# A change to a kernel

A Trainium2 kernel in raw Bass. Each change is traced through the code before it is run; then its result is given, and at the end why.

## The inputs

From the reference program:

~~~python
D_MODEL = 1024
BATCH = 1
SEQ = 256
DEPTH = 1
HEAD_DIM = 64
N_HEADS_MOBA = 8
N_HEADS_RWKV = 8
W_MOBA = N_HEADS_MOBA * HEAD_DIM
W_RWKV = N_HEADS_RWKV * HEAD_DIM
MOBA_BLOCK = 256
MOBA_TOPK = 3
Q_CHUNK = 32
NUM_BUCKETS = 32
MAX_DISTANCE = 1024
D_FF = 2816
DECAY_LORA = 64
AAA_LORA = 64
GATE_LORA = 160
RMS_EPS = 1e-6
GN_EPS = HEAD_DIM * 1e-5
IN_COLS = 3 * W_MOBA + 3 * W_RWKV + 2 * D_MODEL
kernel_name = "hybrid_moba_rwkv7_macaron"
_drawn_inputs = setup_inputs
def setup_inputs(seed: int = 0) -> dict:
    key = jax.random.key(seed)
    ks = iter(jax.random.split(key, 48))
    L, D = DEPTH, D_MODEL
    nrm = lambda shape, s: s * jax.random.normal(next(ks), shape, jnp.float32)
    uni = lambda shape, lo, hi: jax.random.uniform(next(ks), shape, jnp.float32, lo, hi)
    return {
        "x": jax.random.normal(next(ks), (BATCH, SEQ, D), jnp.float32),
        "rel_bias": nrm((NUM_BUCKETS, N_HEADS_MOBA), 0.1),
        "norm_ffn1": 1.0 + nrm((L, D), 0.05),
        "ffn1_gate": _dense(next(ks), (L, D, D_FF), D),
        "ffn1_up": _dense(next(ks), (L, D, D_FF), D),
        "ffn1_down": _dense(next(ks), (L, D_FF, D), D_FF),
        "norm_mix": 1.0 + nrm((L, D), 0.05),
        "w_in": _dense(next(ks), (L, D, IN_COLS), D),
        "mix_rkv": uni((L, 3, W_RWKV), 0.0, 1.0),
        "mix_wag": uni((L, 3, D), 0.0, 1.0),
        "w_lora_a": _dense(next(ks), (L, D, DECAY_LORA), D),
        "w_lora_b": _dense(next(ks), (L, DECAY_LORA, W_RWKV), DECAY_LORA, 0.1),
        "w0": uni((L, W_RWKV), -6.5, -1.5),
        "a_lora_a": _dense(next(ks), (L, D, AAA_LORA), D),
        "a_lora_b": _dense(next(ks), (L, AAA_LORA, W_RWKV), AAA_LORA, 0.1),
        "a0": nrm((L, W_RWKV), 0.1),
        "g_lora_a": _dense(next(ks), (L, D, GATE_LORA), D),
        "g_lora_b": _dense(next(ks), (L, GATE_LORA, W_RWKV), GATE_LORA),
        "k_k": 0.85 + nrm((L, W_RWKV), 0.05),
        "k_a": 1.0 + nrm((L, W_RWKV), 0.05),
        "r_k": nrm((L, N_HEADS_RWKV, HEAD_DIM), 0.1),
        "ln_x_w": 1.0 + nrm((L, W_RWKV), 0.05),
        "ln_x_b": nrm((L, W_RWKV), 0.02),
        "proj_a": _dense(next(ks), (L, W_MOBA, D), W_MOBA),
        "proj_b": _dense(next(ks), (L, W_RWKV, D), W_RWKV),
        "w_out": _dense(next(ks), (L, D, D), D),
        "norm_ffn2": 1.0 + nrm((L, D), 0.05),
        "ffn2_gate": _dense(next(ks), (L, D, D_FF), D),
        "ffn2_up": _dense(next(ks), (L, D, D_FF), D),
        "ffn2_down": _dense(next(ks), (L, D_FF, D), D_FF),
        "norm_final": 1.0 + nrm((D,), 0.05),
    }
def setup_inputs(seed=0):
    import zlib
    import numpy as np
    out = dict(_drawn_inputs(seed))
    spreads = {}
    factors = {'rel_bias': 6.669,
     'w_lora_a': 8.0,
     'w_lora_b': 8.0,
     'a_lora_a': 4.762,
     'a_lora_b': 4.783,
     'a0': 4.563,
     'k_k': 5.559,
     'k_a': 3.994,
     'ln_x_w': 4.118,
     'ln_x_b': 8.0,
     'norm_ffn2': 2.935}
    for name, (base, spread) in spreads.items():
        noise = np.random.default_rng([zlib.crc32(name.encode()), seed]).standard_normal(out[name].shape)
        drawn = base * np.exp(spread * noise) if base else spread * noise
        out[name] = __import__('jax').numpy.asarray(drawn.astype(out[name].dtype))
    for name, factor in factors.items():
        out[name] = (out[name] * factor).astype(out[name].dtype)
    return out
~~~

## The kernel

This version passes the check below. Parts that the changes do not touch are left out, as marked.

~~~python
from contextlib import ExitStack
import concourse.bass as bass
from concourse import mybir
import numpy as np
F32 = mybir.dt.float32
F32R = mybir.dt.float32r
ALU = mybir.AluOpType
ACT = mybir.ActivationFunctionType
P = 128
T = 256
D = 1024
KD = D // P
# ... lines 13 to 15 left out
H = 8
HD = 64
WM = H * HD
HT = WM // P
C = 64
NCH = T // C
# ... lines 22 to 24 left out
GN_EPS = HD * 1e-5
# ... lines 26 to 28 left out
EXP_HALF = float(np.exp(-0.5))
# ... lines 30 to 40 left out
VECS = {}
for _name, _cols in (("norm_ffn1", KD), ("norm_mix", KD), ("norm_ffn2", KD), ("norm_final", KD),
                     ("mix_wag", 3 * KD), ("mix_rkv", 3 * HT), ("w0", HT), ("a0", HT), ("k_k", HT),
# ... lines 44 to 53 stand in the diff
def shape_constants():
# ... lines 55 to 73 stand in the diff
    exact = NB // 2
    large = exact + (np.log(np.maximum(n, exact).astype(np.float32) / np.float32(exact))
                     / np.float32(np.log(MAXD / exact)) * np.float32(NB - exact)).astype(np.int32)
    bucket = np.where(n < exact, n, np.minimum(large, NB - 1))
    c[:NB, C_HOT:C_HOT + 384] = np.arange(NB)[:, None] == bucket[None, :]
    c[:H, C_NEG:C_NEG + 384] = np.where(dist < 0, NEG, 0.0)[None, :]
# ... lines 80 to 91 left out
ab_ready v_ready kc_ready
s_done logits negmax exp_done prob_ready pt_done pt_ready pv_done ya_hi ya_lo
vt_done vt_ready tok_done tok_ready
pair_done pair_ready n_ready g2_ready t2_done
u_done iu_ready tt_done level_done t2_ready inv_ready invT_ready
x1_done as_done as_ready rh_done rh_ready phi_done phi_ready st_done st_ready
y_done y_ready gmean gdiff gsq gvar gstd gscale gspread yb_ready yb_hi yb_lo
proj_a pa_hi pa_lo merged m_hi m_lo x_mix
final_T final_copied final_copied_act out_stored
""".split()
def trunk(nc, A, consts, out):
    bias_dram = nc.dram_tensor("bias_rows", (H, 384), F32, kind="Internal").ap()
    with ExitStack() as ctx:
        def sb(name, shape, dt=F32, scope=ctx):
            return scope.enter_context(nc.sbuf_tensor(name, shape, dt))
        sg = {n: ctx.enter_context(nc.semaphore(n)) for n in SIGNALS}
        w_landed = [ctx.enter_context(nc.semaphore(f"w_landed{i}")) for i in range(2)]
        bank = [ctx.enter_context(nc.psum_tensor(f"bank{i}", [P, 512], F32)) for i in range(8)]
# ... lines 110 to 113 left out
        cst = sb("cst", [P, C_ALL])
# ... lines 115 to 118 left out
        bias_sb = sb("bias_sb", [H, 384])
        idle = sb("idle", [P, 2])
        def mat(name):
            return cst[:, CCOL[name]:CCOL[name] + P]
        ident, flip = mat("ident"), mat("flip")
        rstd2 = rstd[:, 0:T].unsqueeze(1).to_broadcast([P, 2, T])
        def v(name, i):
            return vec[:, VECS[name][0] + i:VECS[name][0] + i + 1]
        with ExitStack() as sc:
# ... lines 128 to 137 left out
            rel = sb("rel", [NB, H], scope=sc)
        with ExitStack() as mix:
            def mb(name, shape, dt=F32, scope=mix):
                return sb(name, shape, dt, scope)
# ... lines 142 to 149 left out
            aa = mb("aa", [P, HT, T])
            AR = mb("AR", [P, 2, HT, T])
            kt = mb("kt", [P, HT, T])
# ... lines 153 to 157 left out
            inv_run = dec[:, :, 1:C + 1]
            dpc = one[:, :, 0:C]
            bc, kc = kkn, tmp
            xa0, xa1 = gates[:, 0:KD], gates[:, KD:2 * KD]
            diff = AR[:, :, :, :].rearrange("p a j t -> p (a j) t")
            run_t = run[:, :, 1:C + 1]
            run_before = run[:, :, 0:C]
            run_end = run[:, :, C:C + 1]
            with ExitStack() as sc:
# ... lines 167 to 177 left out
                flat = aa[:].rearrange("p j t -> p (j t)")
# ... lines 179 to 185 left out
                idec = mb("idec", [P, HT * NCH, C + 1], scope=sc)
            with ExitStack() as sc:
                bias_w = mb("bias_w", [P, H, T], scope=sc)
                bias = mb("bias", [P, H, T], scope=sc)
                lg = mb("lg", [P, 2, 3 * P], scope=sc)
                pt = mb("pt", [P, 2, 3 * P], scope=sc)
                stat = mb("stat", [P, H, 8], scope=sc)
            with ExitStack() as sc:
# ... lines 194 to 210 stand in the diff
                pa = mb("pa", [P, 2, 2, T], scope=sc)
                mg = mb("mg", [P, KD, T], scope=sc)
# ... lines 213 to 218 stand in the diff
        gate_w = [A["ffn1_gate"][0].rearrange("(c p) f -> p c f", p=P),
                  A["ffn2_gate"][0].rearrange("(c p) f -> p c f", p=P)]
        up_w = [A["ffn1_up"][0].rearrange("(c p) f -> p c f", p=P),
# ... lines 222 to 230 left out
        def vector_rows(engine, name, signal):
            (at, cols), src = VECS[name], A[name]
            flat = {1: "d -> d", 2: "l d -> (l d)", 3: "l a d -> (l a d)"}[len(src.shape)]
            src = (src if len(src.shape) == 1 else src.rearrange(flat)).rearrange("(c p) -> c p", p=P)
            engine.dma_start(vec_rows[at:at + cols, :], src).then_inc(signal, 16)
        block = ctx.enter_context(nc.Block())
        @block.sync
        def _(sp):
            def load(n, half, slot, src, kts=KD, first=0):
                if not isinstance(n, int) or n >= 2:
                    sp.wait_ge(sg["lo_ready"], n - 1)
                sp.dma_start(raw[slot][:, first:first + kts], src).then_inc(w_landed[slot], 16)
            xs = A["x"][0].rearrange("(j p) d -> p j d", p=P)
            sp.dma_start(cst[:, 0:P], consts[:, 0:P]).then_inc(sg["ident_in"], 16)
# ... lines 245 to 247 left out
            for f, base, down in FFN:
                load(base, base // 2, 0, gate_w[f][:, :, 0:W])
                if f == 0:
                    sp.dma_start(cst[:, P:C_ALL], consts[:, P:C_ALL]).then_inc(sg["const_in"], 16)
# ... lines 252 to 296 left out
        def _(pool):
            def squares(q, signal, first, step, pairs=4):
                for c in range(pairs):
# ... lines 300 to 305 left out
                    else:
# ... lines 307 to 309 left out
                        nc.gpsimd.tensor_tensor(sqsum[:], sqsum[:], sq[:], ALU.add).then_inc(sg["sq_sum"], 1)
# ... lines 311 to 331 left out
            def mixed(which, dst, signal):
# ... lines 333 to 336 left out
                nc.gpsimd.tensor_tensor(dst, dst, h_m[:, :, 1:T + 1], ALU.add).then_inc(signal, 1)
# ... lines 338 to 342 left out
            pool.dma_start(bias_w[:], bass.AP(bias_dram.tensor, 0, [[1, P], [384, H], [1, T]])).then_inc(sg["bias_in"], 16)
# ... lines 344 to 346 left out
        def _(act):
# ... lines 348 to 354 left out
            def rms_root(q, cols=slice(0, T + 2)):
                act.wait_ge(sg["mean_sq"], q + 1)
                nc.scalar.activation(rstd[:, cols], bank[4][:, cols], ACT.Sqrt,
                                     bias=cst[:, C_EPS:C_EPS + 1]).then_inc(sg["rms_ready"], 1)
# ... lines 359 to 463 left out
            for q in range(4):
# ... lines 465 to 467 left out
                arr = (vt, None, bct, kct)[q]
                dst = AX[:, 0, :, 0:HD] if arr is None else arr[:, 0].rearrange("p (h n) -> p h n", n=HD)
                nc.scalar.activation(dst, bank[0][:].rearrange("p (h n) -> p h n", n=HD),
                                     ACT.Copy).then_inc(sg["vt_ready"], 1)
            def norm_square(J):
                ts = slice(J * P, (J + 1) * P)
                act.wait_ge(sg["gdiff"], J + 1)
                nc.scalar.activation(tmp[:, :, ts], yy[:, :, ts], ACT.Square).then_inc(sg["gsq"], 1)
            def norm_root(J):
                act.wait_ge(sg["gvar"], J + 1)
                nc.scalar.activation(gs[:, 0:H], bank[NORM_BANKS[J][1]][:, 0:H], ACT.Sqrt,
                                     bias=cst[:, C_EPS + 1:C_EPS + 2]).then_inc(sg["gstd"], 1)
            for J in range(2):
# ... lines 481 to 487 stand in the diff
                for lev in range(5):
                    if J and lev == 2:
                        norm_root(0)
# ... lines 491 to 497 stand in the diff
                    nc.scalar.activation(AS[:, 4 * g:4 * g + 4], bank[2 + g][:].rearrange("p (h n) -> p h n", n=P),
                                         ACT.Copy).then_inc(sg["as_ready"], 1)
                if J == 0:
                    hi_at(N_PROJ + 1)
                    act.wait_ge(sg["mix_taken"], 20)
                    for i in range(8):
                        gate = gates[:, 2 * i:2 * i + 2]
                        nc.scalar.activation(gate, gate, ACT.Sigmoid).then_inc(sg["gate_sigmoid"], 1)
                act.wait_ge(sg["y_done"], J + 1)
                for b in range(2):
                    nc.scalar.activation(yy[64 * b:64 * b + 64, :, J * P:(J + 1) * P],
                                         bank[b][64 * b:64 * b + 64, :].rearrange("p (j t) -> p j t", t=P),
                                         ACT.Copy).then_inc(sg["y_ready"], 1)
            for J in range(2):
                if J:
                    norm_square(1)
                    norm_root(1)
                act.wait_ge(sg["yb_ready"], J + 1)
                nc.scalar.activation(ybhi[:, :, J * P:(J + 1) * P], kt[:, :, J * P:(J + 1) * P],
                                     ACT.Copy).then_inc(sg["yb_hi"], 1)
# ... lines 518 to 554 left out
        def _(dve):
# ... lines 556 to 644 left out
            nc.vector.tensor_tensor(bias_sb[:], bank[6][0:H, 0:384], cst[0:H, C_NEG:C_NEG + 384],
                                    ALU.add).then_inc(sg["bias_row_sb"], 1)
# ... lines 647 to 653 left out
            def take(c):
                dve.wait_ge(sg["multiplied"], N_RKV + c + 1)
                src = bank[c % 2][:].rearrange("p (m t) -> p m t", m=2)
# ... lines 657 to 663 left out
                else:
                    dst = (rkv[:, 2 * c:2 * c + 2, 1:T + 1] if c < 6 else qk[:, 2 * (c - 6):2 * (c - 6) + 2] if c < 10
# ... lines 666 to 668 left out
            def shift_mix(which, dst, chunk):
                dve.wait_ge(sg["mix_taken"], chunk)
                src = rkv[:, which * HT:(which + 1) * HT]
# ... lines 672 to 679 left out
            def logits(i):
# ... lines 681 to 685 left out
                nc.vector.tensor_tensor(lg[:, i % 2, 0:2 * P], s[:, 0:2 * P], bias[:, i, 0:2 * P],
                                        ALU.add).then_inc(sg["logits"], 1)
                nc.vector.tensor_tensor(lg[:, i % 2, 2 * P:3 * P], s[:, 2 * P:3 * P], bias[:, i, P:2 * P],
                                        ALU.add).then_inc(sg["logits"], 1)
# ... lines 690 to 708 left out
            for c in range(20):
                take(c)
                if 11 <= c < 11 + H:
# ... lines 712 to 714 left out
                if c == 2:
                    dve.wait_ge(sg["h_diff"], 1)
                    for i in range(KD):
                        nc.vector.scalar_tensor_tensor(out=xa1[:, i], in0=diff[:, i], scalar=v("mix_wag", KD + i),
                                                       in1=h_m1[:, i], op0=ALU.mult,
                                                       op1=ALU.add).then_inc(sg["xa_ready"], 1)
# ... lines 721 to 730 left out
                if c == 6:
                    dve.wait_ge(sg["decay_ready"], 2)
                    dve.wait_ge(sg["pads_zero"], 5)
                    link(nc.vector.tensor_tensor_scan(run[:].rearrange("p a b -> p (a b)"),
                                                      dec[:].rearrange("p a b -> p (a b)"),
                                                      one[:].rearrange("p a b -> p (a b)"), 0.0,
                                                      ALU.mult, ALU.add))
                    link(nc.vector.tensor_tensor_scan(dec[:].rearrange("p a b -> p (a b)"),
                                                      idec[:].rearrange("p a b -> p (a b)"),
                                                      one[:].rearrange("p a b -> p (a b)"), 0.0,
                                                      ALU.mult, ALU.add))
                    dve.wait_ge(sg["a_ready"], HT)
                    for j in range(HT):
                        last = nc.vector.tensor_scalar(kt[:, j], aa[:, j], 1.0, v("k_a", j), ALU.subtract, ALU.mult)
                    link(last)
                    link(nc.vector.scalar_tensor_tensor(out=k[:], in0=kt[:], scalar=1.0, in1=k[:],
                                                        op0=ALU.add, op1=ALU.mult))
                if c == 7:
                    nc.vector.tensor_tensor(view(kt), view(k), inv_run, ALU.mult)
# ... lines 750 to 756 stand in the diff
                        last = nc.vector.scalar_tensor_tensor(out=r[:, j], in0=r[:, j], scalar=v("r_k", j), in1=k[:, j],
                                                              op0=ALU.mult, op1=ALU.mult)
                    last.then_inc(sg["rkk_ready"], 1)
                if c == 9:
# ... lines 761 to 763 left out
                    nc.vector.tensor_copy(wide(tmp), ks[:, 16:32].unsqueeze(2).to_broadcast([P, 16, HD]))\
                        .then_inc(sg["kk_inv"], 1)
                    dve.wait_ge(sg["rkk_sum"], 1)
                    nc.vector.tensor_copy(wide(r), bank[6][:, 0:16].unsqueeze(2).to_broadcast([P, 16, HD]))\
# ... lines 768 to 777 left out
                if c == 11:
                    dve.wait_ge(sg["kk_scaled"], 2)
                    link(nc.vector.tensor_tensor(aa[:], kkn[:], aa[:], ALU.mult))
                if c == 12:
                    link(nc.vector.tensor_tensor(view(aa), view(aa), inv_run, ALU.mult))
                    nc.vector.scalar_tensor_tensor(out=AR[:, 0].rearrange("p j (q c) -> p (j q) c", c=C),
                                                   in0=view(kkn), scalar=-1.0, in1=run_before,
                                                   op0=ALU.mult, op1=ALU.mult).then_inc(sg["ab_ready"], 1)
                if c == 13:
                    dve.wait_ge(sg["ab_ready"], 2)
                    nc.vector.tensor_tensor(view(bc), view(aa), run_end.to_broadcast([P, HT * NCH, C]),
                                            ALU.mult).then_inc(sg["kc_ready"], 1)
                    nc.vector.tensor_tensor(view(kc), view(kt), run_end.to_broadcast([P, HT * NCH, C]),
                                            ALU.mult).then_inc(sg["kc_ready"], 1)
                if c == 15:
                    dve.wait_ge(sg["bonus_done"], 2)
                    for j in range(HT):
                        last = nc.vector.tensor_scalar(k[:, j], k[:, j], v("ln_x_b", j), None, ALU.add)
# ... lines 796 to 798 left out
            for q in range(4):
                if q == 1:
                    dve.wait_ge(sg["ya_hi"], 4)
                    nc.vector.tensor_tensor(yalo[:, 3], bank[5][:, 0:T], yahi[:, 3].bitcast(F32),
                                            ALU.subtract).then_inc(sg["ya_lo"], 1)
                dve.wait_ge(sg["vt_done"], 2 * q + 2)
# ... lines 805 to 811 stand in the diff
                nc.vector.tensor_tensor(yy[:, :, ts], yy[:, :, ts],
                                        bank[NORM_BANKS[J][0]][:].rearrange("p (j t) -> p j t", j=HT),
                                        ALU.subtract).then_inc(sg["gdiff"], 1)
            def norm_scale(J):
                dve.wait_ge(sg["gstd"], J + 1)
                link(nc.vector.reciprocal(gs[:, H:2 * H], gs[:, 0:H]))
                nc.vector.tensor_copy(gx[:].rearrange("p j (a n) -> p (j a) n", a=2),
                                      gs[:, H:2 * H].unsqueeze(2).to_broadcast([P, H, HD])).then_inc(sg["gscale"], 1)
            def norm_apply(J):
                ts = slice(J * P, (J + 1) * P)
                dve.wait_ge(sg["gspread"], J + 1)
                link(nc.vector.tensor_tensor(yy[:, :, ts], yy[:, :, ts],
                                             bank[NORM_BANKS[J][0]][:].rearrange("p (j t) -> p j t", j=HT), ALU.mult))
                dve.wait_ge(sg["bonus_done"], 3)
                for j in range(HT):
                    last = nc.vector.scalar_tensor_tensor(out=yy[:, j, ts], in0=yy[:, j, ts], scalar=v("ln_x_w", j),
                                                          in1=k[:, j, ts], op0=ALU.mult, op1=ALU.add)
                link(last)
# ... lines 830 to 854 stand in the diff
                    if J and lev == 3:
                        norm_scale(0)
# ... lines 857 to 869 stand in the diff
                    .then_inc(sg["tok_ready"], 1)
                if J:
                    norm_apply(0)
                dve.wait_ge(sg["rh_done"], J + 1)
                rs = AR[:, 1, :, J * P:(J + 1) * P]
                nc.vector.tensor_tensor(rs, bank[5][:].rearrange("p (j t) -> p j t", t=P), rs, ALU.add)\
                    .then_inc(sg["rh_ready"], 1)
                if J == 0:
                    lo(N_PROJ + 1, 1)
                dve.wait_ge(sg["phi_done"], J + 1)
                for c in range(2):
                    src = bank[6 + c][:].rearrange("p (a j n) -> p a j n", a=2, j=HT)
                    ends = dpc.rearrange("p (j q) n -> p j q n", q=NCH)[:, :, 2 * J + c]
                    nc.vector.tensor_tensor(phi[:, c, 0], src[:, 0], ends, ALU.add)
                    last = nc.vector.tensor_copy(phi[:, c, 1], src[:, 1])
                    if J == 0 and c == 0:
                        nc.vector.tensor_copy(state[:, 1], src[:, 1])
                last.then_inc(sg["phi_ready"], 1)
                dve.wait_ge(sg["phi_ready"], J + 1)
                for c in range(2):
                    q = 2 * J + c
                    if 1 <= q <= 2:
                        dve.wait_ge(sg["st_done"], q)
                        for b in range(2):
                            bs = slice(64 * b, 64 * b + 64)
                            nc.vector.tensor_tensor(state[bs, q + 1], phi[bs, c, 1],
                                                    bank[2 + b][bs, 0:HT * C].rearrange("p (j n) -> p j n", n=C),
                                                    ALU.add).then_inc(sg["st_ready"], 1)
            norm_centre(1)
            norm_scale(1)
            for J in range(2):
                if J:
                    norm_apply(1)
                dve.wait_ge(sg["yb_hi"], J + 1)
                ts = slice(J * P, (J + 1) * P)
                nc.vector.tensor_tensor(yblo[:, :, ts], kt[:, :, ts], ybhi[:, :, ts].bitcast(F32),
                                        ALU.subtract).then_inc(sg["yb_lo"], 1)
# ... lines 907 to 922 left out
            for c in range(4):
# ... lines 924 to 928 left out
                nc.vector.tensor_tensor(mg[:, 2 * c:2 * c + 2], mg[:, 2 * c:2 * c + 2], pa[:, c % 2],
                                        ALU.add).then_inc(sg["merged"], 1)
# ... lines 931 to 939 left out
            for c in range(4):
                dve.wait_ge(sg["multiplied"], N_OUT + c + 1)
                nc.vector.tensor_tensor(x[:, 2 * c:2 * c + 2], x[:, 2 * c:2 * c + 2], bank2(4 + c % 2),
                                        ALU.add).then_inc(sg["x_mix"], 1)
# ... lines 944 to 958 left out
        def _(pe):
            mm = nc.tensor.matmul
            def part(dst, lhsT, rhs, start=False):
                return mm(dst, lhsT, rhs, start=start, stop=True, skip_group_check=True)
# ... lines 963 to 990 left out
            def ffn(f, base, down, q):
# ... lines 992 to 998 left out
                if f == 0:
                    pe.wait_ge(sg["vec_in"], 16 * len(VECS))
                    nc.tensor.transpose(bank[5][:, 0:NVEC], vec_rows[:], ident[0:NVEC, 0:NVEC]).then_inc(sg["vecT"], 1)
# ... lines 1002 to 1032 left out
            nc.tensor.transpose(bank[7][:, 0:KD], vec_rows[0:KD], ident[0:KD, 0:KD]).then_inc(sg["gain1_T"], 1)
# ... lines 1034 to 1091 left out
            for j in range(HT):
                dst = bank[4 + j // 2][:, (j % 2) * T:(j % 2 + 1) * T]
# ... lines 1094 to 1098 left out
            def attend(i):
                if i < H:
                    j, bs = i // 2, slice(64 * (i % 2), 64 * (i % 2) + 64)
# ... lines 1102 to 1109 left out
                if 1 <= i <= H:
# ... lines 1111 to 1117 left out
                    nc.tensor.transpose(b[:, 2 * P:3 * P], lg[:, h % 2, P:2 * P], ident).then_inc(sg["pt_done"], 1)
                if i >= 2:
                    h = i - 2
                    j, bs = h // 2, slice(64 * (h % 2), 64 * (h % 2) + 64)
# ... lines 1122 to 1130 left out
            for c in range(10, 12):
                pe.wait_ge(sg["lo_ready"], N_RKV + c + 1)
                pe.wait_ge(sg["mix_taken"], c - 1)
                for j in range(2):
                    ts = slice(j * P, (j + 1) * P)
                    dst = bank[c % 2][:, j * T:(j + 1) * T]
# ... lines 1137 to 1149 left out
                for q in range(2 * (c - 10), 2 * (c - 10) + 2):
                    last = mm(bank[4 + q % 2][:], flip, bias_w[:, 2 * q:2 * q + 2], start=True, stop=True)
# ... lines 1152 to 1157 left out
            for q in range(4):
                if q == 1:
                    attend(9)
                for J in range(2):
# ... lines 1162 to 1165 left out
                    for j in range(HT):
                        src = (vv[:, j], AR[:, 0, j], bc[:, j], kc[:, j])[q]
                        last = nc.tensor.transpose(bank[J][:, j * P:(j + 1) * P], src[:, J * P:(J + 1) * P], ident)
                    last.then_inc(sg["vt_done"], 1)
            def norm_mean(J):
                pe.wait_ge(sg["y_ready"], 2 * J + 2)
                mm(bank[NORM_BANKS[J][0]][:], mat("head_mean"), yy[:, :, J * P:(J + 1) * P], start=True,
                   stop=True).then_inc(sg["gmean"], 1)
            def norm_var(J):
                pe.wait_ge(sg["gsq"], J + 1)
                for j in range(HT):
                    last = part(bank[NORM_BANKS[J][1]][:, 2 * j:2 * j + 2], tmp[:, j, J * P:(J + 1) * P],
                                mat("head_mean")[:, 0:P:HD], j == 0)
                last.then_inc(sg["gvar"], 1)
            def norm_spread(J):
                pe.wait_ge(sg["gscale"], J + 1)
# ... lines 1182 to 1239 stand in the diff
                        norm_spread(0)
                pe.wait_ge(sg["tok_ready"], 5 + J)
# ... lines 1242 to 1254 stand in the diff
                    for c in range(2):
                        cs = slice(64 * c, 64 * c + 64)
                        part(bank[6 + c][bs, j * C:(j + 1) * C], AS[cs, h, 0:HD], bct[cs, J, hc], j == 0)
                for h in range(H):
                    j, bs, hc = h // 2, slice(64 * (h % 2), 64 * (h % 2) + 64), slice(h * HD, (h + 1) * HD)
                    for c in range(2):
                        cs = slice(64 * c, 64 * c + 64)
                        psi = bank[6 + c][bs, (HT + j) * C:(HT + j + 1) * C]
                        part(psi, bct[cs, J, hc], AS[cs, h, HD:P])
                        last = part(psi, kct[cs, J, hc], vt[cs, J, hc])
# ... lines 1265 to 1275 stand in the diff
                    q = 2 * J + c
                    if q == 0:
                        continue
                    if q >= 2:
                        pe.wait_ge(sg["st_ready"], 2 * (q - 1))
                    if q < NCH - 1:
                        for h in range(H):
                            j, bs = h // 2, slice(64 * (h % 2), 64 * (h % 2) + 64)
                            last = part(bank[2 + h % 2][bs, j * C:(j + 1) * C], phi[bs, c, 0, j], state[bs, q, j],
                                        j == 0)
                        last.then_inc(sg["st_done"], 1)
                    for h in range(H):
                        j, bs = h // 2, slice(64 * (h % 2), 64 * (h % 2) + 64)
                        last = part(bank[h % 2][bs, j * P + c * C:j * P + (c + 1) * C], state[bs, q, j],
                                    AR[bs, 1, j, q * C:(q + 1) * C])
                last.then_inc(sg["y_done"], 1)
            def proj_a(c, m):
                if m == 0 and c < 2:
                    pe.wait_ge(sg["lo_ready"], N_PROJ + c + 1)
                if m == 0 and c >= 2:
# ... lines 1296 to 1310 left out
            pe.wait_ge(sg["yb_lo"], 2)
# ... lines 1312 to 1362 left out
~~~

## The check

Each version is built for the chip and then run in the instruction-level simulator with its race detector on. The run must end, and the outputs must be finite and agree with the reference within bounds. A version can fail by a data race, a semaphore race, a deadlock, NaN or inf, wrong values, a read of memory that it has not written, or a refusal by the build. The simulator fills memory that was never written with NaN and refuses most reads of bytes that still belong to an earlier tile. The race detector takes semaphore waits and drains, with what follows from them, as order. Queue order serves between TensorE's matmuls and transposes, except in the row-tile case below; on another engine it does not order a compute instruction's write after an earlier compute instruction's read, whatever the distance. It also counts as data races, when nothing orders them, two engines on one PSUM bank and 32-partition quadrant, reads included; two matmuls from different row tiles of one tiling mode into one bank and quadrant; and two Pool instructions in which different Q7 cores both read or both write the same 16 partitions, the cores being counted from each operand's start partition. A wait on an engine's compute instruction covers its earlier compute instructions. Most reads of SBUF or PSUM bytes last written under another tensor's name are refused, padding included.

## Change 1, to the kernel above

~~~diff
--- before.py
+++ after.py
@@ -44,10 +44,11 @@
                      ("k_a", HT), ("r_k", HT), ("ln_x_w", HT), ("ln_x_b", HT)):
     VECS[_name] = (sum(c for _, c in VECS.values()), _cols)
 NVEC = sum(c for _, c in VECS.values())
-CONSTS = ("ident", "flip", "mean_d", "head_sum", "head_mean", "low_a", "low_r", "g2", "lev2", "lev4",
-          "lev8", "lev16", "lev32")
+CONSTS = ("ident", "flip", "mean_d", "head_sum", "head_mean")
+MASKS = ("eye", "low_a", "low_r", "g2", "lev2", "lev4", "lev8", "lev16", "lev32")
 CCOL = {name: i * P for i, name in enumerate(CONSTS)}
-C_SUI, C_EPS = len(CONSTS) * P, len(CONSTS) * P + HD
+MCOL = {name: len(CONSTS) * P + i * C for i, name in enumerate(MASKS)}
+C_EPS = len(CONSTS) * P + len(MASKS) * C
 C_HOT = C_EPS + 2
 C_NEG = C_HOT + 384
 C_ALL = C_NEG + 384
@@ -55,19 +56,21 @@
     c = np.zeros((P, C_ALL), np.float32)
     i = np.arange(P)[:, None]
     j = np.arange(P)[None, :]
-    same = i // C == j // C
     eye = i == j
     mats = {
         "ident": eye, "flip": i + j == P - 1, "mean_d": np.full((P, P), 1.0 / D),
         "head_sum": i // HD == j // HD, "head_mean": (i // HD == j // HD) / HD,
-        "low_a": same & (i < j), "low_r": same & (i <= j),
-        "g2": eye | ((i // 2 == j // 2) & (i < j)),
+    }
+    t, s = i % C, np.arange(C)[None, :]
+    masks = {
+        "eye": t == s, "low_a": t < s, "low_r": t <= s, "g2": (t == s) | ((t // 2 == s // 2) & (t < s)),
     }
     for b in (2, 4, 8, 16, 32):
-        mats[f"lev{b}"] = eye | ((i // (2 * b) == j // (2 * b)) & (i // b % 2 == 1) & (j // b % 2 == 0))
+        masks[f"lev{b}"] = (t == s) | ((t // (2 * b) == s // (2 * b)) & (t // b % 2 == 1) & (s // b % 2 == 0))
+    for name, m in masks.items():
+        c[:, MCOL[name]:MCOL[name] + C] = m
     for name, m in mats.items():
         c[:, CCOL[name]:CCOL[name] + P] = m
-    c[:, C_SUI:C_SUI + HD] = i % HD == np.arange(HD)[None, :]
     c[:, C_EPS], c[:, C_EPS + 1] = RMS_EPS, GN_EPS
     dist = T - 1 - np.arange(384)
     n = np.maximum(dist, 0)
@@ -194,17 +197,17 @@
                 vt = mb("vt", [P, 2, WM], scope=sc)
                 bct = mb("bct", [P, 2, WM], scope=sc)
                 kct = mb("kct", [P, 2, WM], scope=sc)
-                NR = mb("NR", [P, H, 2, P], scope=sc)
-                KK = mb("KK", [P, H, 2, P], scope=sc)
-                G = mb("G", [P, H, P], scope=sc)
-                TT = mb("TT", [P, H, P], scope=sc)
-                IU = mb("IU", [P, H, P], scope=sc)
+                NR = mb("NR", [P, H, 2, C], scope=sc)
+                KK = mb("KK", [P, H, 2, C], scope=sc)
+                G = mb("G", [P, H, C], scope=sc)
+                TT = mb("TT", [P, H, C], scope=sc)
+                IU = mb("IU", [P, H, C], scope=sc)
+                AS = mb("AS", [P, H, P], scope=sc)
                 phi = mb("phi", [P, 2, 2, HT, C], scope=sc)
                 state = mb("state", [P, NCH, HT, C], scope=sc)
                 AX = mb("AX", [P, 2, H, P], scope=sc)
                 gs = mb("gs", [P, 2 * H], scope=sc)
                 gx = mb("gx", [P, HT, P], scope=sc)
-                AS = IU
             with ExitStack() as sc:
                 ybhi = mb("ybhi", [P, HT, T], F32R, scope=sc)
                 yblo = mb("yblo", [P, HT, T], F32R, scope=sc)
@@ -213,6 +216,8 @@
                 mhi = mb("mhi", [P, KD, T], F32R, scope=sc)
                 mlo = mb("mlo", [P, KD, T], F32R, scope=sc)
         h_m1 = h_m[:, :, 1:T + 1]
+        HALVES = (slice(0, C), slice(C, P))
+        stacked = lambda b: b[:, 0:4 * C].rearrange("p (h n) -> p h n", n=C)
         NORM_BANKS = ((0, 1), (4, 5))
         FINAL = ((0, 1), (5, 6))
         yy = r
@@ -481,7 +486,7 @@
                 for g in range(2):
                     hs = slice(4 * g, 4 * g + 4)
                     act.wait_ge(sg["t2_done"], 2 * J + g + 1)
-                    nc.scalar.activation(TT[:, hs], bank[6 + g][:].rearrange("p (h n) -> p h n", n=P),
+                    nc.scalar.activation(TT[:, hs], stacked(bank[6 + g]),
                                          ACT.Copy).then_inc(sg["t2_ready"], 1)
                 if J:
                     norm_square(0)
@@ -491,7 +496,7 @@
                     for g in range(2):
                         hs = slice(4 * g, 4 * g + 4)
                         act.wait_ge(sg["level_done"], J * 10 + lev * 2 + g + 1)
-                        nc.scalar.activation(G[:, hs], bank[6 + g][:].rearrange("p (h n) -> p h n", n=P),
+                        nc.scalar.activation(G[:, hs], stacked(bank[6 + g]),
                                              ACT.Copy).then_inc(sg["invT_ready"], 1)
                 for g in range(2):
                     act.wait_ge(sg["as_done"], 2 * J + g + 1)
@@ -750,7 +755,7 @@
                     dve.wait_ge(sg["xg_ready"], KD + 1)
                     link(nc.vector.tensor_tensor(AR[:, 1].rearrange("p j (q c) -> p (j q) c", c=C), view(r), run_t,
                                                  ALU.mult))
-                    nc.vector.tensor_tensor(dpc, cst[:, C_SUI:C_SUI + C].unsqueeze(1).to_broadcast([P, HT * NCH, C]),
+                    nc.vector.tensor_tensor(dpc, cst[:, MCOL["eye"]:MCOL["eye"] + C].unsqueeze(1).to_broadcast([P, HT * NCH, C]),
                                             run_end.to_broadcast([P, HT * NCH, C]), ALU.mult).then_inc(sg["ab_ready"], 1)
                 if c == 8:
                     for j in range(HT):
@@ -805,7 +810,6 @@
                 arr = (vt, None, bct, kct)[q]
                 dst = AX[:, 1, :, 0:HD] if arr is None else arr[:, 1].rearrange("p (h n) -> p h n", n=HD)
                 nc.vector.tensor_copy(dst, bank[1][:].rearrange("p (h n) -> p h n", n=HD)).then_inc(sg["tok_ready"], 1)
-            eye4 = ident.unsqueeze(1).to_broadcast([P, 4, P])
             def norm_centre(J):
                 ts = slice(J * P, (J + 1) * P)
                 dve.wait_ge(sg["gmean"], J + 1)
@@ -830,25 +834,26 @@
                 dve.wait_ge(sg["g_ready"], 2)
                 nc.vector.tensor_tensor(kt[:, :, ts], yy[:, :, ts], gg[:, :, ts], ALU.mult).then_inc(sg["yb_ready"], 1)
             for J in range(2):
-                def mask(name, n):
-                    return mat(name).unsqueeze(1).to_broadcast([P, n, P])
-                for q in range(8):
-                    dve.wait_ge(sg["pair_done"], 8 * J + q + 1)
-                    par, pos, dst = q % 2, q // 2 % 2, (NR, KK)[q // 4]
-                    heads = dst[:, 4 * pos + par:4 * pos + par + 3:2]
-                    src = bank[2 + q % 4][:].rearrange("p (h a t) -> p h a t", h=2, a=2)
-                    nc.vector.tensor_tensor(heads[:, :, 0], src[:, :, 0], mask("low_a", 2), ALU.mult)
-                    nc.vector.tensor_tensor(heads[:, :, 1], src[:, :, 1], mask("low_r", 2),
+                def mask(name):
+                    return cst[:, MCOL[name]:MCOL[name] + C].unsqueeze(1).to_broadcast([P, 4, C])
+                for q in range(4):
+                    dve.wait_ge(sg["pair_done"], 4 * J + q + 1)
+                    dst = (NR, KK)[q // 2][:, 4 * (q % 2):4 * (q % 2) + 4]
+                    src = bank[2 + q][:].rearrange("p (h a t) -> p h a t", h=4, a=2)
+                    nc.vector.tensor_tensor(dst[:, :, 0], src[:, :, 0], mask("low_a"), ALU.mult)
+                    nc.vector.tensor_tensor(dst[:, :, 1], src[:, :, 1], mask("low_r"),
                                             ALU.mult).then_inc(sg["pair_ready"], 1)
-                    if q == 3:
-                        dve.wait_ge(sg["pair_ready"], 8 * J + 4)
+                    if q == 1:
                         for g in range(2):
                             hs = slice(4 * g, 4 * g + 4)
-                            nc.vector.tensor_tensor(NR[:, hs, 0], NR[:, hs, 0], eye4, ALU.add).then_inc(sg["n_ready"], 1)
+                            dve.wait_ge(sg["pair_ready"], 4 * J + g + 1)
+                            nc.vector.tensor_tensor(NR[:, hs, 0], NR[:, hs, 0], mask("eye"), ALU.add)\
+                                .then_inc(sg["n_ready"], 1)
                         for g in range(2):
                             hs = slice(4 * g, 4 * g + 4)
                             dve.wait_ge(sg["n_ready"], 2 * J + g + 1)
-                            nc.vector.tensor_tensor(G[:, hs], NR[:, hs, 0], mask("g2", 4), ALU.mult).then_inc(sg["g2_ready"], 1)
+                            nc.vector.tensor_tensor(G[:, hs], NR[:, hs, 0], mask("g2"), ALU.mult)\
+                                .then_inc(sg["g2_ready"], 1)
                 if J:
                     norm_centre(0)
                 for lev in range(5):
@@ -857,13 +862,13 @@
                     for g in range(2):
                         hs = slice(4 * g, 4 * g + 4)
                         dve.wait_ge(sg["u_done"], J * 10 + lev * 2 + g + 1)
-                        nc.vector.tensor_tensor(IU[:, hs], bank[4 + g][:].rearrange("p (h n) -> p h n", n=P),
-                                                mask(f"lev{2 << lev}", 4), ALU.mult).then_inc(sg["iu_ready"], 1)
+                        nc.vector.tensor_tensor(IU[:, hs], stacked(bank[4 + g]), mask(f"lev{2 << lev}"),
+                                                ALU.mult).then_inc(sg["iu_ready"], 1)
                     if lev < 4:
                         for g in range(2):
                             hs = slice(4 * g, 4 * g + 4)
                             dve.wait_ge(sg["tt_done"], J * 8 + lev * 2 + g + 1)
-                            nc.vector.tensor_copy(TT[:, hs], bank[2 + g][:].rearrange("p (h n) -> p h n", n=P))\
+                            nc.vector.tensor_copy(TT[:, hs], stacked(bank[2 + g]))\
                                 .then_inc(sg["inv_ready"], 1)
                 dve.wait_ge(sg["x1_done"], J + 1)
                 nc.vector.tensor_copy(AX[:, J, :, HD:P], bank[2][:].rearrange("p (h n) -> p h n", n=HD))\
@@ -1182,58 +1187,61 @@
                 for j in range(HT):
                     last = nc.tensor.transpose(bank[NORM_BANKS[J][0]][:, j * P:(j + 1) * P], gx[:, j], ident)
                 last.then_inc(sg["gspread"], 1)
+            CROSSED = ((0, 0), (1, 1), (0, 1), (1, 0))
+            def blocks(dst, lhsT, rhs, g):
+                for i in range(4):
+                    for cs in HALVES:
+                        last = part(dst[cs, i * C:(i + 1) * C], lhsT[cs, 4 * g + i], rhs[cs, 4 * g + i], i == 0)
+                return last
+            def turned(dst, src, g):
+                for i in range(4):
+                    for cs in HALVES:
+                        last = part(dst[cs, i * C:(i + 1) * C], src[cs, 4 * g + i],
+                                    cst[cs, MCOL["eye"]:MCOL["eye"] + C], i == 0)
+                return last
             pe.wait_ge(sg["ya_lo"], HT)
             for J in range(2):
                 sl = slice(J * P, (J + 1) * P)
                 pe.wait_ge(sg["ab_ready"], 2)
                 if J:
                     pe.wait_ge(sg["st_ready"], 2)
-                for q in range(8):
-                    par, pos = q % 2, q // 2 % 2
-                    bs = slice(64 * par, 64 * par + 64)
-                    if q >= 4:
-                        pe.wait_ge(sg["pair_ready"], 8 * J + q - 3)
-                    for t in range(2):
-                        j = 2 * pos + t
-                        last = part(bank[2 + q % 4][:, t * 2 * P:(t + 1) * 2 * P], (aa, kt)[q // 4][bs, j, sl],
-                                    AR[bs, :, j, sl], t == 0)
+                for q in range(4):
+                    g = q % 2
+                    for j in (2 * g, 2 * g + 1):
+                        for par, c in CROSSED:
+                            i, hb = 2 * (j - 2 * g) + par, HALVES[par]
+                            ts = slice(J * P + c * C, J * P + (c + 1) * C)
+                            last = part(bank[2 + q][HALVES[c], i * P:(i + 1) * P], (aa, kt)[q // 2][hb, j, ts],
+                                        AR[hb, :, j, ts], j == 2 * g and par == c)
                     last.then_inc(sg["pair_done"], 1)
                 for g in range(2):
                     pe.wait_ge(sg["g2_ready"], 2 * J + g + 1)
-                    for i in range(4):
-                        last = nc.tensor.transpose(bank[6 + g][:, i * P:(i + 1) * P], G[:, 4 * g + i], ident)
-                    last.then_inc(sg["t2_done"], 1)
+                    turned(bank[6 + g], G, g).then_inc(sg["t2_done"], 1)
                 if J:
                     norm_mean(0)
                 for lev in range(5):
                     for g in range(2):
                         if lev == 0:
                             pe.wait_ge(sg["t2_ready"], 2 * J + g + 1)
-                            pe.wait_ge(sg["pair_ready"], 8 * J + 7 + g)
+                            pe.wait_ge(sg["pair_ready"], 4 * J + 3 + g)
                         else:
                             pe.wait_ge(sg["inv_ready"], 8 * J + 2 * (lev - 1) + g + 1)
-                            for i in range(4):
-                                last = nc.tensor.transpose(bank[6 + g][:, i * P:(i + 1) * P], TT[:, 4 * g + i], ident)
-                            last.then_inc(sg["level_done"], 1)
-                        for i in range(4):
-                            last = part(bank[4 + g][:, i * P:(i + 1) * P], NR[:, 4 * g + i, 0], TT[:, 4 * g + i],
-                                        i == 0)
-                        last.then_inc(sg["u_done"], 1)
+                            turned(bank[6 + g], TT, g).then_inc(sg["level_done"], 1)
+                        blocks(bank[4 + g], NR[:, :, 0], TT, g).then_inc(sg["u_done"], 1)
                     if lev == 4:
                         for h in range(H):
-                            last = part(bank[2][:, h * HD:(h + 1) * HD], KK[:, h, 0], vt[:, J, h * HD:(h + 1) * HD], h == 0)
+                            for cs in HALVES:
+                                last = part(bank[2][cs, h * HD:(h + 1) * HD], KK[cs, h, 0],
+                                            vt[cs, J, h * HD:(h + 1) * HD], h == 0)
                         last.then_inc(sg["x1_done"], 1)
                     for g in range(2):
                         pe.wait_ge(sg["iu_ready"], 10 * J + 2 * lev + g + 1)
                         if lev:
                             pe.wait_ge(sg["invT_ready"], 10 * J + 2 * (lev - 1) + g + 1)
-                        for i in range(4):
-                            h = 4 * g + i
-                            if lev < 4:
-                                last = part(bank[2 + g][:, i * P:(i + 1) * P], G[:, h], IU[:, h], i == 0)
-                            else:
-                                last = part(bank[6 + g][:, i * P:(i + 1) * P], IU[:, h], G[:, h], i == 0)
-                        last.then_inc(sg["tt_done"] if lev < 4 else sg["level_done"], 1)
+                        if lev < 4:
+                            blocks(bank[2 + g], G, IU, g).then_inc(sg["tt_done"], 1)
+                        else:
+                            blocks(bank[6 + g], IU, G, g).then_inc(sg["level_done"], 1)
                     if J and lev == 0:
                         norm_var(0)
                     if J and lev == 3:
@@ -1242,13 +1250,17 @@
                 for g in range(2):
                     pe.wait_ge(sg["invT_ready"], 10 * J + 8 + g + 1)
                     for i in range(4):
-                        last = part(bank[2 + g][:, i * P:(i + 1) * P], G[:, 4 * g + i], AX[:, J, 4 * g + i], i == 0)
+                        for cs in HALVES:
+                            last = part(bank[2 + g][cs, i * P:(i + 1) * P], G[cs, 4 * g + i], AX[cs, J, 4 * g + i],
+                                        i == 0)
                     last.then_inc(sg["as_done"], 1)
-                for h in range(H):
-                    if h % 4 == 0:
-                        pe.wait_ge(sg["as_ready"], 2 * J + h // 4 + 1)
-                    j, bs = h // 2, slice(64 * (h % 2), 64 * (h % 2) + 64)
-                    last = part(bank[5][bs, j * P:(j + 1) * P], AS[:, h, 0:HD], NR[:, h, 1], j == 0)
+                for j in range(HT):
+                    if j % 2 == 0:
+                        pe.wait_ge(sg["as_ready"], 2 * J + j // 2 + 1)
+                    for par, c in CROSSED:
+                        h, cs = 2 * j + par, HALVES[c]
+                        last = part(bank[5][HALVES[par], j * P + c * C:j * P + (c + 1) * C], AS[cs, h, 0:HD],
+                                    NR[cs, h, 1], j == 0 and par == c)
                 last.then_inc(sg["rh_done"], 1)
                 for h in range(H):
                     j, bs, hc = h // 2, slice(64 * (h % 2), 64 * (h % 2) + 64), slice(h * HD, (h + 1) * HD)
@@ -1265,11 +1277,15 @@
                 last.then_inc(sg["phi_done"], 1)
                 if J:
                     pe.wait_ge(sg["yb_ready"], 1)
-                for h in range(H):
-                    j, bs, hc = h // 2, slice(64 * (h % 2), 64 * (h % 2) + 64), slice(h * HD, (h + 1) * HD)
-                    dst = bank[h % 2][bs, j * P:(j + 1) * P]
-                    part(dst, AS[:, h, HD:P], NR[:, h, 1], j == 0)
-                    part(dst, vt[:, J, hc], KK[:, h, 1])
+                for j in range(HT):
+                    for t in range(2):
+                        for par, c in CROSSED:
+                            h, cs = 2 * j + par, HALVES[c]
+                            dst = bank[par][HALVES[par], j * P + c * C:j * P + (c + 1) * C]
+                            if t == 0:
+                                part(dst, AS[cs, h, HD:P], NR[cs, h, 1], j == 0 and par == c)
+                            else:
+                                part(dst, vt[cs, J, h * HD:(h + 1) * HD], KK[cs, h, 1])
                 pe.wait_ge(sg["phi_ready"], J + 1)
                 pe.wait_ge(sg["rh_ready"], J + 1)
                 for c in range(2):
~~~

### Trace

**Step 1. Hunks in order.**
- Constants: the 128-wide masks become `MASKS` of C = 64 columns. `C_SUI` becomes `MCOL["eye"]`, and `C_EPS`, `C_HOT`, `C_NEG` and `C_ALL` shift.
- `shape_constants`: masks are built on `i % C`, so both 64-row halves hold the same mask.
- Allocation: `NR, KK` become [P,H,2,C] and `G, TT, IU` [P,H,C]. `AS` gets its own [P,H,P] and is no longer an alias of `IU`.
- Helpers: `HALVES` and `stacked`, which reads columns 0..255 of a bank.
- ACT: `TT` and `G` are copied from `stacked(bank[6+g])`.
- DVE: `dpc` uses the "eye" mask; `eye4` goes; 4 pair trips replace 8, with `pair_ready` 4 per J; `IU` and `TT` come from `stacked` banks.
- PE: `CROSSED`, `blocks` and `turned`; pairs, turns, levels, x1, as, rh and y become matmuls with K = 64.

**Step 2. Constants and space.** The old `C_ALL` is 13·128 + 64 + 2 + 768 = 2498. The new one is 5·128 + 9·64 + 2 + 768 = 1986. `NR` and `KK` drop from 8192 to 4096 bytes per partition each, `G`, `TT` and `IU` from 4096 to 2048 each, and `AS` adds 4096. The total shrinks, so space closes. Some constant uses are in left-out lines; they are not judged.

**Step 3. Mask values.** Does dropping `same` lose anything? Each kept block is one 64-by-64 diagonal block, so `t < s` inside the block equals the old diagonal part. The off-diagonal blocks were zero under `same`. The `lev{b}` masks reach b = 32, pairs of 64, and stay inside a block. The arithmetic is equivalent.

**Step 4. Semaphore counts.** DVE waits `pair_done` up to 4J+4, and PE posts one per q with q in 0..3. The two `pair_ready` waits for `NR` are 4J+1 and 4J+2, both already issued before them on DVE at q = 1. PE at level 0 waits `4 * J + 3 + g`: for J = 0, values 3 and 4. Value 3 covers q = 0, 1, 2, so banks 2, 3 and 4 have been read; `blocks(bank[4], ...)` may write. Value 4 covers bank 5. For J = 1 they are 7 and 8, and the last increment is 8. No deadlock comes from these counts.

**Step 5. Removed waits.** The old `pe.wait_ge(sg["pair_ready"], 8 * J + q - 3)` protected reuse of banks 2..5 by q = 4..7. There are now four trips on four banks, so no reuse happens within one J. For J = 1, PE has passed `rh_ready` for bank 5, `iu_ready` for bank 4 and `st_ready` 2 for banks 2 and 3. These close.

**Step 6. `turned` and `blocks`.** Both use `dst[cs]`, `lhsT[cs]`, `rhs[cs]`. Rows 0..63 write partitions 0..63, and rows 64..127 write partitions 64..127. The two row tiles never share a quadrant. The start flag at i = 0 is given once per half, and the Trainium skill's page on PSUM limits the clear to the quadrants written, so the second half does not clear the first. All 256 columns that `stacked` reads are written. x1 and as follow the same pattern, and both close.

**Step 7. The pair products.** The lines are

`for par, c in CROSSED:` and `part(bank[2 + q][HALVES[c], i * P:(i + 1) * P], (aa, kt)[q // 2][hb, j, ts], AR[hb, :, j, ts], ...)` with `hb = HALVES[par]`.

The contraction rows are `hb`, so the row tile is par: 0 or 64. The output partitions are `HALVES[c]`. By hand for q = 0, g = 0, j = 0, bank 2:
- (0,0): row tile 0, output partitions 0..63, columns 0..127, start.
- (1,1): row tile 64, output partitions 64..127, columns 128..255, start.
- (0,1): row tile 0, output partitions 64..127, columns 0..127.
- (1,0): row tile 64, output partitions 0..63, columns 128..255.

Question: do different row tiles meet in one bank and quadrant? The second and third both write bank 2, partitions 64..127, from row tiles 64 and 0. The first and fourth both write bank 2, partitions 0..63, from row tiles 0 and 64. Columns are disjoint, but the rule goes by bank and quadrant.

Is the tiling mode one and the same? Each has K = 64 and M = 64 (`ts` is 64 columns of `lhsT`), so yes. Is there a wait between them? The inner loops hold no `wait_ge`; the only signal is `pair_done` on the last. The Trainium skill's PSUM page states that different row tiles may not access one bank at once and that software must synchronise them. The check takes queue order between TensorE instructions, except between matmuls from different row tiles of one tiling mode into one bank and quadrant. Nothing closes this suspicion.

**Step 8. The old form for contrast.** Before, `par = q % 2` chose both the row tile and the trip, with the bank `2 + q % 4`, so one bank saw one row tile per use. A return to that bank waited for `pair_ready`. That separation is what the hunk removes.

**Step 9. Remaining places.** rh writes `bank[5][HALVES[par], ...]` from `AS[cs, ...]` with `cs = HALVES[c]`. For j = 0 and par 0, (0,0) and (0,1) come from row tiles 0 and 64 into bank 5, partitions 0..63: the same conflict. y writes `bank[par][HALVES[par], ...]` from both c halves: the same again, with accumulation over t. The old rh and y used all 128 rows and had a single row tile. The unchanged phi lines use `bank[6 + c]` with row tile c, so they stay separate.

**Step 10. Other accesses.** `AS` no longer aliases `IU`; ACT writes it after `as_done`, and PE reads it after `as_ready`. For J = 1, `as_done` covers PE's earlier reads. This closes. `lhsT` and `rhs` start at the same partition in each new matmul, and each output fits one bank: no ground for a refusal here.

**Step 11. Weighing.** Values and counts hold if matmuls run in order. The earliest fault is in the first pair group, J = 0, q = 0: unordered matmuls of two row tiles in bank 2, on every schedule, before rh and y repeat it. The forecast is a data race through a PSUM bank conflict.

Verdict before the run: it fails with a data race (chance of passing: 6 in 100).

### Result

The version failed with a data race.

~~~text
PsumBankConflict: PSUM bank conflict (core 0): PE WRITE(bank2) and the earlier PE WRITE(bank2) both use PSUM bank 2, partitions 64-95, and nothing orders them: the earlier instruction is PE instruction #2749 and engine PE is only synchronized with PE instructions through #2739. PSUM collision: two Tensor Engine matmuls from different row tiles (stationary operands at SBUF partitions 64 and 0, tiling mode 64x64) write the same PSUM bank quadrant (partitions 64-127 and 64-127) without ordering. The PE array runs different row tiles of one tiling mode concurrently; on trn2 this is NRT error 1004 (PSUM_COLLISION) at 4 or more fp32 columns per matmul and silently wrong sums at 1-2 columns.
Prior Instruction I-3590 :  PE Matmult out=[dt.float32@bank2_set+32896:[[512, 64], [1, 128]]] in=[dt.float32@AR_set+131136:[[2048, 64], [1024, 2], [1, 64]], dt.float32@aa_set+65600:[[1024, 64], [1, 64]]] start_tensor_calc=True stop_tensor_calc=True tile_size=(64, 64) tile_position=(64, 64) 
Current Instruction I-3591 :  PE Matmult out=[dt.float32@bank2_set+32768:[[512, 64], [1, 128]]] in=[dt.float32@AR_set+64:[[2048, 64], [1024, 2], [1, 64]], dt.float32@aa_set+64:[[1024, 64], [1, 64]]] start_tensor_calc=False stop_tensor_calc=True tile_size=(64, 64) tile_position=(0, 64) 
~~~

## Trying a fix

Step 7 found it: the message's stationary partitions 64 (I-3590) and 0 (I-3591) are `HALVES[par]`, meeting in bank 2, partitions 64-127. Step 9 adds rh and y. One bank per row tile cures all three; y's later `state` products also need order, which `phi_done` can carry.

~~~diff
--- before.py
+++ after.py
@@ -510,7 +510,6 @@
                         nc.scalar.activation(gate, gate, ACT.Sigmoid).then_inc(sg["gate_sigmoid"], 1)
                 act.wait_ge(sg["y_done"], J + 1)
-                for b in range(2):
-                    nc.scalar.activation(yy[64 * b:64 * b + 64, :, J * P:(J + 1) * P],
-                                         bank[b][64 * b:64 * b + 64, :].rearrange("p (j t) -> p j t", t=P),
+                for c in range(2):
+                    nc.scalar.activation(yy[:, :, J * P + c * C:J * P + (c + 1) * C], stacked(bank[c]),
                                          ACT.Copy).then_inc(sg["y_ready"], 1)
             for J in range(2):
@@ -839,5 +838,5 @@
                 for q in range(4):
                     dve.wait_ge(sg["pair_done"], 4 * J + q + 1)
-                    dst = (NR, KK)[q // 2][:, 4 * (q % 2):4 * (q % 2) + 4]
+                    dst = (NR, KK)[q // 2][:, q % 2:q % 2 + 7:2]
                     src = bank[2 + q][:].rearrange("p (h a t) -> p h a t", h=4, a=2)
                     nc.vector.tensor_tensor(dst[:, :, 0], src[:, :, 0], mask("low_a"), ALU.mult)
@@ -847,5 +846,5 @@
                         for g in range(2):
                             hs = slice(4 * g, 4 * g + 4)
-                            dve.wait_ge(sg["pair_ready"], 4 * J + g + 1)
+                            dve.wait_ge(sg["pair_ready"], 4 * J + 2)
                             nc.vector.tensor_tensor(NR[:, hs, 0], NR[:, hs, 0], mask("eye"), ALU.add)\
                                 .then_inc(sg["n_ready"], 1)
@@ -877,7 +876,8 @@
                     norm_apply(0)
                 dve.wait_ge(sg["rh_done"], J + 1)
-                rs = AR[:, 1, :, J * P:(J + 1) * P]
-                nc.vector.tensor_tensor(rs, bank[5][:].rearrange("p (j t) -> p j t", t=P), rs, ALU.add)\
-                    .then_inc(sg["rh_ready"], 1)
+                for c in range(2):
+                    rs = AR[:, 1, :, J * P + c * C:J * P + (c + 1) * C]
+                    last = nc.vector.tensor_tensor(rs, stacked(bank[4 + c]), rs, ALU.add)
+                last.then_inc(sg["rh_ready"], 1)
                 if J == 0:
                     lo(N_PROJ + 1, 1)
@@ -1207,11 +1207,10 @@
                     pe.wait_ge(sg["st_ready"], 2)
                 for q in range(4):
-                    g = q % 2
-                    for j in (2 * g, 2 * g + 1):
-                        for par, c in CROSSED:
-                            i, hb = 2 * (j - 2 * g) + par, HALVES[par]
+                    hb = HALVES[q % 2]
+                    for j in range(HT):
+                        for c in range(2):
                             ts = slice(J * P + c * C, J * P + (c + 1) * C)
-                            last = part(bank[2 + q][HALVES[c], i * P:(i + 1) * P], (aa, kt)[q // 2][hb, j, ts],
-                                        AR[hb, :, j, ts], j == 2 * g and par == c)
+                            last = part(bank[2 + q][HALVES[c], j * P:(j + 1) * P], (aa, kt)[q // 2][hb, j, ts],
+                                        AR[hb, :, j, ts], j == 0)
                     last.then_inc(sg["pair_done"], 1)
                 for g in range(2):
@@ -1260,6 +1259,6 @@
                     for par, c in CROSSED:
                         h, cs = 2 * j + par, HALVES[c]
-                        last = part(bank[5][HALVES[par], j * P + c * C:j * P + (c + 1) * C], AS[cs, h, 0:HD],
-                                    NR[cs, h, 1], j == 0 and par == c)
+                        last = part(bank[4 + c][HALVES[par], j * C:(j + 1) * C], AS[cs, h, 0:HD],
+                                    NR[cs, h, 1], j == 0)
                 last.then_inc(sg["rh_done"], 1)
                 for h in range(H):
@@ -1275,5 +1274,4 @@
                         part(psi, bct[cs, J, hc], AS[cs, h, HD:P])
                         last = part(psi, kct[cs, J, hc], vt[cs, J, hc])
-                last.then_inc(sg["phi_done"], 1)
                 if J:
                     pe.wait_ge(sg["yb_ready"], 1)
@@ -1282,9 +1280,10 @@
                         for par, c in CROSSED:
                             h, cs = 2 * j + par, HALVES[c]
-                            dst = bank[par][HALVES[par], j * P + c * C:j * P + (c + 1) * C]
+                            dst = bank[c][HALVES[par], j * C:(j + 1) * C]
                             if t == 0:
-                                part(dst, AS[cs, h, HD:P], NR[cs, h, 1], j == 0 and par == c)
+                                part(dst, AS[cs, h, HD:P], NR[cs, h, 1], j == 0)
                             else:
-                                part(dst, vt[cs, J, h * HD:(h + 1) * HD], KK[cs, h, 1])
+                                last = part(dst, vt[cs, J, h * HD:(h + 1) * HD], KK[cs, h, 1])
+                last.then_inc(sg["phi_done"], 1)
                 pe.wait_ge(sg["phi_ready"], J + 1)
                 pe.wait_ge(sg["rh_ready"], J + 1)
@@ -1303,5 +1302,5 @@
                     for h in range(H):
                         j, bs = h // 2, slice(64 * (h % 2), 64 * (h % 2) + 64)
-                        last = part(bank[h % 2][bs, j * P + c * C:j * P + (c + 1) * C], state[bs, q, j],
+                        last = part(bank[c][bs, j * C:(j + 1) * C], state[bs, q, j],
                                     AR[bs, 1, j, q * C:(q + 1) * C])
                 last.then_inc(sg["y_done"], 1)
~~~

Pair banks now see one `par`, and the rh and y banks one `c`. The `state` products in banks 0 and 1 follow `phi_ready`, which now follows y. Bank 4 is free after `iu_ready`, and `rh_ready` guards its reuse. Every increment total is kept, and no allocation changes. The added risks are a miscopied layout, the later `phi_done`, and left-out lines that use these banks; a pass is the likelier outcome. Chance of passing: 84 in 100.

The patched version passed the check.

The pass confirms that one bank per row tile for the pairs, rh and y's `AS` and `vt` terms, together with `phi_done` behind y for its `state` terms, satisfies the check, values included; it was not run on a chip. The patch cures the fault. Moving `phi_done` behind y gives up the overlap of the DVE's phi reads with y, and at J = 1 also holds them behind PE's `yb_ready` wait. Both `NR` groups now wait for two pair trips. No run tested a hunk alone.

## Why change 1 failed

The Trainium skill's PSUM page decides it: different row tiles may not write one bank and quadrant at once, and disjoint columns do not help. Before the change, each pair bank took one parity, rh had one 128-row tile, and y's 128-row terms were of another tiling mode than its 64-row `state` terms. A chip would be harmed: each pair matmul has 128 columns, and the page gives error 1004 at 4 or more.

The trace in hindsight. The forecast was right, by the true cause. Step 7 decided it: its second and third trips, (1,1) and (0,1), are the very pair reported.

Step 9 is false in "The old rh and y used all 128 rows": only the `AS` and `vt` terms of y did; the terms on `state[bs, q, j]` used 64. It thereby missed that, in the changed y, those terms also meet the `AS[cs, ...]` terms from the other row tile. Its findings on rh and y were not run as faults. The patched version has neither, by its new banks and by `phi_done` placed behind y.

Step 1 is false for the pairs, which do not become K = 64: the old `(aa, kt)[q // 4][bs, j, sl]` already contracted 64 rows, and what shrank is their output, from 128 partitions by 256 columns to 64 by 128. The counts of steps 2, 4 and 5 recompute correctly. The result settles that queue order gave no help. The values of change 1 as it stood remain not run; those of the patched version agree with the reference.

To carry over. When matmuls are cut into smaller pieces or their outputs are regrouped into other banks, list for each one its row tile (start of the contraction rows), bank and output quadrants. Writes from two row tiles of one tiling mode need a wait or an explicit drain between them, or separate banks or quadrants; disjoint columns are not enough.
